# A change to a kernel

A Trainium2 kernel in Tile. Each change is traced through the code before it is run; then its result is given, and at the end why.

## The inputs

From the reference program:

~~~python
D_MODEL = 1024
BATCH = 1
SEQ = 256
DEPTH = 2
N_HEADS = 16
N_KV_HEADS = 4
HEAD_DIM = D_MODEL // N_HEADS
GROUP = N_HEADS // N_KV_HEADS
QKV_DIM = (N_HEADS + 2 * N_KV_HEADS) * HEAD_DIM
ROT_DIM = HEAD_DIM // 4
ROPE_THETA = 500000.0
MOBA_BLOCK = 256
MOBA_TOPK = 3
MOBA_QCHUNK = 16
SWA_WINDOW = 128
D_FF = 3584
N_EXPERTS = 8
TOP_K = 2
PLE_DIM = 256
LN_EPS = 1e-5
N_EVEN = (DEPTH + 1) // 2
N_ODD = DEPTH // 2
kernel_name = "moba_swa_sink_deepnorm_moe_hybrid"
_drawn_inputs = setup_inputs
def setup_inputs(seed: int = 0) -> dict:
    key = jax.random.key(seed)
    ks = jax.random.split(key, 20)
    f32 = jnp.float32
    beta = (8.0 * DEPTH) ** -0.25
    def nrm(k, shape, fan_in, scale=1.0):
        return jax.random.normal(k, shape, f32) * (scale * fan_in ** -0.5)
    x = jax.random.normal(ks[0], (BATCH, SEQ, D_MODEL), f32)
    p = jax.random.normal(ks[1], (DEPTH, BATCH, SEQ, PLE_DIM), f32)
    positions = jnp.broadcast_to(jnp.arange(SEQ, dtype=jnp.int32)[None, :], (BATCH, SEQ))
    w_qkv = nrm(ks[2], (DEPTH, D_MODEL, QKV_DIM), D_MODEL)
    w_o = nrm(ks[3], (DEPTH, N_HEADS * HEAD_DIM, D_MODEL), N_HEADS * HEAD_DIM, beta)
    ln_mix_g = 1.0 + 0.05 * jax.random.normal(ks[4], (DEPTH, D_MODEL), f32)
    ln_mix_b = 0.02 * jax.random.normal(ks[5], (DEPTH, D_MODEL), f32)
    ln_ffn_g = 1.0 + 0.05 * jax.random.normal(ks[6], (DEPTH, D_MODEL), f32)
    ln_ffn_b = 0.02 * jax.random.normal(ks[7], (DEPTH, D_MODEL), f32)
    sinks = 0.5 * jax.random.normal(ks[8], (N_ODD, N_HEADS), f32)
    w_ffn_gate = nrm(ks[9], (N_EVEN, D_MODEL, D_FF), D_MODEL)
    w_ffn_up = nrm(ks[10], (N_EVEN, D_MODEL, D_FF), D_MODEL)
    w_ffn_down = nrm(ks[11], (N_EVEN, D_FF, D_MODEL), D_FF, beta)
    w_router = nrm(ks[12], (N_ODD, D_MODEL, N_EXPERTS), D_MODEL)
    w_exp_gate = nrm(ks[13], (N_ODD, N_EXPERTS, D_MODEL, D_FF), D_MODEL)
    w_exp_up = nrm(ks[14], (N_ODD, N_EXPERTS, D_MODEL, D_FF), D_MODEL)
    w_exp_down = nrm(ks[15], (N_ODD, N_EXPERTS, D_FF, D_MODEL), D_FF, beta)
    w_ple_proj = nrm(ks[16], (DEPTH, PLE_DIM, D_MODEL), PLE_DIM, 0.5)
    w_ple_gate = nrm(ks[17], (DEPTH, D_MODEL, D_MODEL), D_MODEL)
    return {"x": x, "p": p, "positions": positions, "w_qkv": w_qkv, "w_o": w_o,
            "ln_mix_g": ln_mix_g, "ln_mix_b": ln_mix_b, "ln_ffn_g": ln_ffn_g, "ln_ffn_b": ln_ffn_b,
            "sinks": sinks, "w_ffn_gate": w_ffn_gate, "w_ffn_up": w_ffn_up, "w_ffn_down": w_ffn_down,
            "w_router": w_router, "w_exp_gate": w_exp_gate, "w_exp_up": w_exp_up, "w_exp_down": w_exp_down,
            "w_ple_proj": w_ple_proj, "w_ple_gate": w_ple_gate}
def setup_inputs(seed=0):
    import zlib
    import numpy as np
    out = dict(_drawn_inputs(seed))
    spreads = {}
    factors = {'sinks': 8.0}
    for name, (base, spread) in spreads.items():
        noise = np.random.default_rng([zlib.crc32(name.encode()), seed]).standard_normal(out[name].shape)
        drawn = base * np.exp(spread * noise) if base else spread * noise
        out[name] = __import__('jax').numpy.asarray(drawn.astype(out[name].dtype))
    for name, factor in factors.items():
        out[name] = (out[name] * factor).astype(out[name].dtype)
    return out
~~~

## The kernel

This version passes the check below.

~~~python
import math
from contextlib import ExitStack
import numpy as np
import concourse.bass as bass
import concourse.tile as tile
from concourse import mybir
from concourse._compat import with_exitstack
from concourse.masks import make_identity
F32 = mybir.dt.float32
F32R = mybir.dt.float32r
BF16 = mybir.dt.bfloat16
I32 = mybir.dt.int32
U32 = mybir.dt.uint32
AF = mybir.ActivationFunctionType
ALU = mybir.AluOpType
AX = mybir.AxisListType
PSUM = bass.MemoryType.PSUM
P = 128
D = 1024
S = 256
NT = S // P
KD = D // P
NH, NKV, DH = 16, 4, 64
NQ = NH * DH
NK = NKV * DH
QKV = NQ + 2 * NK
ROT = DH // 4
HALF = ROT // 2
THETA = 500000.0
DFF = 3584
NE = 8
PLE = 256
DEPTH = 2
EPS = 1e-5
ALPHA = (2.0 * DEPTH) ** 0.25
NEG = -1e30
CB = 512
NFC = DFF // CB
C = 128
RAW, HL = 3, 4
PIECE = 1024
@with_exitstack
def trunk(ctx: ExitStack, tc: tile.TileContext, a: dict, out: bass.AP):
    nc = tc.nc
    const = ctx.enter_context(tc.tile_pool(name="const", bufs=1))
    act = ctx.enter_context(tc.tile_pool(name="act", bufs=1))
    wraw = ctx.enter_context(tc.tile_pool(name="wraw", bufs=1))
    whl = ctx.enter_context(tc.tile_pool(name="whl", bufs=1))
    ps = ctx.enter_context(tc.tile_pool(name="ps", bufs=1, space=PSUM))
    def acc_bank(name):
        return ps.tile([P, CB], F32, tag="acc", bufs=4, name=name)
    def gu_bank(name):
        return ps.tile([P, CB], F32, tag="gu", bufs=2, name=name)
    def tr_bank(name):
        return ps.tile([P, CB], F32, tag="tr", bufs=2, name=name)
    def dram(t, offset, ap):
        return bass.AP(tensor=t.tensor, offset=t.offset + offset, ap=ap)
    rings = [(wraw, "raw", RAW, whl, "", HL)]
    turn = {"raw": 0, "hl": 0}
    def ring_slot(kind):
        n = turn[kind]
        turn[kind] += 1
        sizes = [r[:3] if kind == "raw" else r[3:] for r in rings]
        k = n % sum(z[2] for z in sizes)
        for z in sizes:
            if k < z[2]:
                return z
            k -= z[2]
    def own_ring(pool, nraw, nhl):
        rings.append((pool, "xraw", nraw, pool, "x", nhl))
        turn["raw"] = turn["hl"] = 0
    def drop_ring():
        rings.pop()
        turn["raw"] = turn["hl"] = 0
    def w_load(src, row0, nk, width, col0, cols, name, parts=1):
        pool, tag, size = ring_slot("raw")
        raw = pool.tile([P, 2048], F32, tag=tag, bufs=size, name=f"raw_{name}")
        m = nk // parts
        for i in range(parts):
            nc.sync.dma_start(
                raw[:, i * m * cols:(i + 1) * m * cols].rearrange("p (k c) -> p k c", c=cols),
                dram(src, (row0 + i * m * P) * width + col0, [[width, P], [P * width, m], [1, cols]]),
            )
        return raw, nk, cols, name
    def w_split(loaded, piece=PIECE, on=None):
        raw, nk, cols, name = loaded
        on = on or nc.vector
        pool, tag, size = ring_slot("hl")
        hi = pool.tile([P, 2048], F32R, tag=tag + "hi", bufs=size, name=f"hi_{name}")
        lo = pool.tile([P, 2048], F32R, tag=tag + "lo", bufs=size, name=f"lo_{name}")
        n = nk * cols
        for i in range(n // piece):
            cs = slice(i * piece, (i + 1) * piece)
            nc.scalar.activation(hi[:, cs], raw[:, cs], AF.Copy)
            on.tensor_tensor(lo[:, cs], raw[:, cs], hi[:, cs].bitcast(F32), op=ALU.subtract)
        return (hi[:, :n].rearrange("p (k c) -> p k c", c=cols),
                lo[:, :n].rearrange("p (k c) -> p k c", c=cols))
    def w_unit(*args, parts=1, piece=PIECE, on=None):
        return w_split(w_load(*args, parts=parts), piece, on)
    def mm3(o, xh, xl, wh, wl, start, stop):
        nc.tensor.matmul(o, xh, wh, start=start, stop=False)
        nc.tensor.matmul(o, xh, wl, start=False, stop=False)
        nc.tensor.matmul(o, xl, wh, start=False, stop=stop)
    def split_psum(hi, lo, src):
        nc.scalar.activation(hi, src, AF.Copy)
        nc.vector.tensor_tensor(lo, src, hi.bitcast(F32), op=ALU.subtract)
    x = []
    for t in range(NT):
        xt = act.tile([P, D], F32, tag=f"x{t}", name=f"x_in{t}")
        nc.sync.dma_start(xt, a["x"][0, t * P:(t + 1) * P, :])
        x.append(xt)
    ident = const.tile([P, P], F32, name="ident")
    make_identity(nc, ident)
    identb = const.tile([P, P], BF16, name="identb")
    nc.vector.tensor_copy(identb, ident)
    posi = const.tile([P, NT], I32, name="posi")
    nc.sync.dma_start(posi, a["positions"].rearrange("b (t p) -> p (b t)", p=P))
    m_own = const.tile([P, P], BF16, name="m_own")
    nc.gpsimd.memset(m_own, 0.0)
    nc.gpsimd.affine_select(m_own, m_own, pattern=[[-1, P]], compare_op=ALU.is_ge, fill=NEG,
                            base=0, channel_multiplier=1)
    m_two = []
    for i in range(DEPTH):
        m = const.tile([P, 2, P], BF16, name=f"m_two{i}")
        nc.gpsimd.memset(m, 0.0)
        if i % 2 == 1:
            nc.gpsimd.affine_select(m[:, 0, :], m[:, 0, :], pattern=[[1, P]],
                                    compare_op=ALU.is_gt, fill=NEG, base=0, channel_multiplier=-1)
        nc.gpsimd.affine_select(m[:, 1, :], m[:, 1, :], pattern=[[-1, P]],
                                compare_op=ALU.is_ge, fill=NEG, base=0, channel_multiplier=1)
        m_two.append(m)
    mhalf = const.tile([P, 1], F32, name="mhalf")
    nc.vector.memset(mhalf, -0.5)
    inv = (np.float32(1.0) / np.power(np.float32(THETA), np.arange(0, ROT, 2, dtype=np.float32) / np.float32(ROT))).astype(np.float32)
    invt = const.tile([P, NT, HALF], F32, name="invt")
    for j in range(HALF):
        nc.vector.memset(invt[:, :, j:j + 1], float(inv[j]))
    cosd = const.tile([P, NT, 2, HALF], F32, name="cosd")
    sinn = const.tile([P, NT, 2, HALF], F32, name="sinn")
    def rope_tables():
        posf = const.tile([P, NT], F32, name="posf")
        nc.vector.tensor_copy(posf, posi)
        ang = const.tile([P, NT, HALF], F32, name="ang")
        nc.vector.tensor_tensor(ang, invt, posf[:, :, None].to_broadcast([P, NT, HALF]), op=ALU.mult)
        w = [const.tile([P, NT, HALF], F32, name=f"rw{i}") for i in range(4)]
        kk, kh, kl, r = w
        magic = 12582912.0
        two_pi = 2.0 * math.pi
        def cut(v, bits):
            m, e = math.frexp(v)
            return math.ldexp(math.floor(m * 2.0 ** bits), e - bits)
        c1 = cut(two_pi, 12)
        c2 = cut(two_pi - c1, 12)
        c3 = two_pi - c1 - c2
        nc.vector.tensor_scalar(kk, ang, 1.0 / two_pi, magic, op0=ALU.mult, op1=ALU.add)
        nc.vector.tensor_scalar(kk, kk, magic, None, op0=ALU.subtract)
        nc.vector.tensor_scalar(kh, kk, 1.0 / 2048.0, magic, op0=ALU.mult, op1=ALU.add)
        nc.vector.tensor_scalar(kh, kh, magic, 2048.0, op0=ALU.subtract, op1=ALU.mult)
        nc.vector.tensor_tensor(kl, kk, kh, op=ALU.subtract)
        src = ang
        for n, cc in ((kh, c1), (kl, c1), (kh, c2), (kl, c2), (kk, c3)):
            nc.vector.scalar_tensor_tensor(r, n, -cc, src, op0=ALU.mult, op1=ALU.add)
            src = r
        lim = 3.1415925
        nc.vector.tensor_scalar(r, r, lim, -lim, op0=ALU.min, op1=ALU.max)
        nc.scalar.activation(sinn[:, :, 1, :], r, AF.Sin)
        nc.vector.tensor_scalar(sinn[:, :, 0, :], sinn[:, :, 1, :], -1.0, None, op0=ALU.mult)
        nc.vector.tensor_scalar(kk, r, -1.0, None, op0=ALU.mult)
        nc.vector.tensor_tensor(kk, kk, r, op=ALU.max)
        nc.vector.tensor_scalar(kk, kk, -1.0, math.pi / 2, op0=ALU.mult, op1=ALU.add)
        nc.scalar.activation(cosd[:, :, 0, :], kk, AF.Sin)
        nc.vector.tensor_copy(cosd[:, :, 1, :], cosd[:, :, 0, :])
    rope_tables()
    def transposed(xt, t, name):
        hi = act.tile([P, KD, P], F32R, tag="xTh", bufs=2, name=f"xTh_{name}{t}")
        lo = act.tile([P, KD, P], F32R, tag="xTl", bufs=2, name=f"xTl_{name}{t}")
        for h in range(2):
            pt = tr_bank(f"pt_{name}{t}{h}")
            for k in range(4):
                nc.tensor.transpose(pt[:, k * P:(k + 1) * P], xt[:, (4 * h + k) * P:(4 * h + k + 1) * P], ident)
            v = pt.rearrange("p (k t) -> p k t", k=4)
            split_psum(hi[:, 4 * h:4 * h + 4, :], lo[:, 4 * h:4 * h + 4, :], v)
        return hi, lo
    def ln_params(g, b, i):
        lg = act.tile([P, D], F32, tag="lng", name="lng")
        lb = act.tile([P, D], F32, tag="lnb", name="lnb")
        nc.sync.dma_start(lg, dram(g, i * D, [[0, P], [1, D]]))
        nc.sync.dma_start(lb, dram(b, i * D, [[0, P], [1, D]]))
        return lg, lb
    def layer_norm(z, lg, lb, xo, t):
        st = act.tile([P, 2, nc.vector.BN_STATS_DIM], F32, tag=f"st{t}", name="st")
        for c in range(2):
            nc.vector.bn_stats(st[:, c, :], z[:, c * CB:(c + 1) * CB])
        mv = act.tile([P, 4], F32, tag=f"mv{t}", name="mv")
        nc.vector.bn_aggr(mv[:, 0:2], st.rearrange("p a b -> p (a b)"))
        nc.vector.tensor_scalar(mv[:, 2:3], mv[:, 1:2], EPS, None, op0=ALU.add)
        nc.gpsimd.tensor_tensor(mv[:, 3:4], mv[:, 2:3], mhalf, op=ALU.pow)
        for c in range(2):
            cs = slice(c * CB, (c + 1) * CB)
            nc.vector.scalar_tensor_tensor(z[:, cs], z[:, cs], mv[:, 0:1], lg[:, cs], op0=ALU.subtract, op1=ALU.mult)
            nc.vector.scalar_tensor_tensor(xo[:, cs], z[:, cs], mv[:, 3:4], lb[:, cs], op0=ALU.mult, op1=ALU.add)
    def new_x(t, name):
        return act.tile([P, D], F32, tag=f"x{t}", name=f"{name}{t}")
    def ple_proj(i):
        pv = act.tile([P, NT, 2, P], F32, tag="z0", name=f"p{i}")
        w = act.tile([P, NT, 2, 2, P], F32R, tag="z1", name=f"pT{i}")
        nc.sync.dma_start(pv, a["p"][i, 0].rearrange("(t q) (k c) -> q t k c", t=NT, k=2))
        for t in range(NT):
            pt = tr_bank(f"plt{i}{t}")
            for k in range(2):
                nc.tensor.transpose(pt[:, k * P:(k + 1) * P], pv[:, t, k, :], ident)
            split_psum(w[:, t, 0], w[:, t, 1], pt[:, :2 * P].rearrange("p (k t) -> p k t", k=2))
        pT = [(w[:, t, 0], w[:, t, 1]) for t in range(NT)]
        src = dram(a["w_ple_proj"], i * PLE * D, [[1, 1]])
        wh, wl = w_unit(src, 0, 2, D, 0, D, f"pp{i}")
        pj = {}
        for t in range(NT):
            for c in range(2):
                b = acc_bank(f"pj{i}{t}{c}")
                for k in range(2):
                    cs = slice(c * CB, (c + 1) * CB)
                    mm3(b, pT[t][0][:, k, :], pT[t][1][:, k, :], wh[:, k, cs], wl[:, k, cs], k == 0, k == 1)
                s = act.tile([P, CB], F32, tag=f"pj{t}{c}", name=f"pj{t}{c}")
                nc.scalar.activation(s, b, AF.Copy)
                pj[t, c] = s
        return pj
    def mixer(i, x, xT):
        odd = i % 2 == 1
        with tc.tile_pool(name=f"mix{i}", bufs=1, reuse_waits="tile") as mp:
            lg, lb = ln_params(a["ln_mix_g"], a["ln_mix_b"], i)
            wq, wo = a["w_qkv"], a["w_o"]
            kT = [(mp.tile([P, 2, 2, S], F32R, name=f"kTh{h}"), mp.tile([P, 2, 2, S], F32R, name=f"kTl{h}"))
                  for h in range(2)]
            kz = [mp.tile([P, NKV, 3 * DH], F32, tag=f"kz{t}", name=f"kz{t}") for t in range(NT)]
            v = [mp.tile([P, NK], F32, tag=f"v{t}", name=f"v{t}") for t in range(NT)]
            for t in range(NT):
                nc.gpsimd.memset(kz[t], 0.0)
            if odd:
                sk = mp.tile([P, NH], F32, name="sk")
                nc.sync.dma_start(sk, dram(a["sinks"], (i // 2) * NH, [[0, P], [1, NH]]))
            def project(j):
                us = []
                for h in range(2):
                    src = dram(wq, i * D * QKV, [[1, 1]])
                    us.append(w_unit(src, h * 4 * P, 4, QKV, j * CB, CB, f"qkv{i}{j}{h}"))
                banks = []
                for t in range(NT):
                    b = gu_bank(f"qkv{i}{j}{t}")
                    for k in range(KD):
                        wh, wl = us[k // 4]
                        mm3(b, xT[t][0][:, k, :], xT[t][1][:, k, :], wh[:, k % 4, :], wl[:, k % 4, :],
                            k == 0, k == KD - 1)
                    banks.append(b)
                return banks
            def rope(xv, nh, t, name):
                tmp = mp.tile([P, 8, 2, HALF], F32, tag="rtmp", bufs=2, name="rtmp")
                r = xv[:, :, 0:ROT].rearrange("p h (a d) -> p h a d", a=2)
                for s in range(2):
                    nc.vector.tensor_tensor(
                        tmp[:, :nh, s, :], r[:, :, 1 - s, :],
                        sinn[:, t, None, s, :].to_broadcast([P, nh, HALF]), op=ALU.mult)
                for s in range(2):
                    nc.vector.tensor_tensor(
                        r[:, :, s, :], r[:, :, s, :],
                        cosd[:, t, None, s, :].to_broadcast([P, nh, HALF]), op=ALU.mult)
                nc.vector.tensor_tensor(r, r, tmp[:, :nh], op=ALU.add)
            kv = project(2)
            for t in range(NT):
                nc.vector.tensor_copy(kz[t][:, :, DH:2 * DH], kv[t][:, 0:NK].rearrange("p (g d) -> p g d", g=NKV))
                nc.scalar.activation(v[t], kv[t][:, NK:2 * NK], AF.Copy)
                rope(kz[t][:, :, DH:2 * DH], NKV, t, "k")
            for h in range(2):
                kTh, kTl = kT[h]
                for t in range(NT):
                    pt = tr_bank(f"kt{i}{h}{t}")
                    for gg in range(2):
                        for b in range(2):
                            c0 = DH if b == 0 else 0
                            nc.tensor.transpose(pt[:, (2 * gg + b) * P:(2 * gg + b + 1) * P],
                                                kz[t][:, 2 * h + gg, c0:c0 + P], ident)
                    split_psum(kTh[:, :, :, t * P:(t + 1) * P], kTl[:, :, :, t * P:(t + 1) * P],
                               pt.rearrange("p (g b t) -> p g b t", g=2, b=2))
            aTs = [(mp.tile([P, KD, P], F32R, name=f"aTh{t}"), mp.tile([P, KD, P], F32R, name=f"aTl{t}")) for t in range(NT)]
            def attend(h, t, q_bank):
                q = mp.tile([P, 8, DH], F32, tag="q", bufs=2, name="q")
                nc.scalar.activation(q.rearrange("p h d -> p (h d)"), q_bank, AF.Copy, scale=DH ** -0.5)
                rope(q, 8, t, "q")
                qTh = mp.tile([P, 4, P], F32R, tag="qTh", bufs=2, name="qTh")
                qTl = mp.tile([P, 4, P], F32R, tag="qTl", bufs=2, name="qTl")
                pt = tr_bank(f"qt{i}{h}{t}")
                for pr in range(4):
                    nc.tensor.transpose(pt[:, pr * P:(pr + 1) * P],
                                        q[:, 2 * pr:2 * pr + 2, :].rearrange("p h d -> p (h d)"), ident)
                split_psum(qTh, qTl, pt.rearrange("p (k t) -> p k t", k=4))
                nkey = (t + 1) * P
                hb = CB // nkey
                kTh, kTl = kT[h]
                PT = {}
                for bank in range(8 // hb):
                    sb = (acc_bank if h == 0 or bank >= 2 else gu_bank)(f"s{i}{h}{t}{bank}")
                    mask = m_own if t == 0 else m_two[i].rearrange("p a k -> p (a k)")
                    nc.tensor.matmul(sb, identb, mask[:, None, :].to_broadcast([P, hb, nkey]), start=True, stop=False)
                    npair = hb // 2
                    for pp in range(npair):
                        pr = bank * npair + pp
                        g = pr // 2
                        o = sb[:, pp * 2 * nkey:(pp + 1) * 2 * nkey].rearrange("p (b k) -> p b k", b=2)
                        last = pp == npair - 1
                        nc.tensor.matmul(o, qTh[:, pr, :], kTh[:, g, :, 0:nkey], start=False, stop=False)
                        nc.tensor.matmul(o, qTh[:, pr, :], kTl[:, g, :, 0:nkey], start=False, stop=False)
                        nc.tensor.matmul(o, qTl[:, pr, :], kTh[:, g, :, 0:nkey], start=False, stop=last)
                    h0 = h * 8 + bank * hb
                    s3 = sb.rearrange("p (h k) -> p h k", h=hb)
                    sm = mp.tile([P, 3, 4], F32, tag="sm", bufs=4, name="sm")
                    nm, su, rs = sm[:, 0, :hb], sm[:, 1, :hb], sm[:, 2, :hb]
                    nc.vector.tensor_reduce(nm, s3, axis=AX.X, op=ALU.max, negate=True)
                    if odd:
                        es = mp.tile([P, 4], F32, tag="es", bufs=4, name="es")
                        nc.vector.scalar_tensor_tensor(nm, sk[:, h0:h0 + hb], -1.0, nm, op0=ALU.mult, op1=ALU.min)
                        nc.vector.tensor_tensor(es[:, :hb], sk[:, h0:h0 + hb], nm, op=ALU.add)
                        nc.scalar.activation(es[:, :hb], es[:, :hb], AF.Exp)
                    pm = mp.tile([P, CB], F32, tag="pm", bufs=2, name="pm")
                    for hh in range(hb):
                        nc.scalar.activation(pm[:, hh * nkey:(hh + 1) * nkey], s3[:, hh, :], AF.Exp,
                                             bias=nm[:, hh:hh + 1], accum_out=su[:, hh:hh + 1])
                    if odd:
                        nc.vector.tensor_tensor(su, su, es[:, :hb], op=ALU.add)
                    nc.vector.reciprocal(rs, su)
                    for hh in range(hb):
                        nc.vector.tensor_scalar(pm[:, hh * nkey:(hh + 1) * nkey], pm[:, hh * nkey:(hh + 1) * nkey],
                                                rs[:, hh:hh + 1], None, op0=ALU.mult)
                    pt = tr_bank(f"pt{i}{h}{t}{bank}")
                    for b in range(4):
                        nc.tensor.transpose(pt[:, b * P:(b + 1) * P], pm[:, b * P:(b + 1) * P], ident)
                    pT = mp.tile([P, 4, P], F32, tag="pT", bufs=4, name="pT")
                    (nc.scalar.copy if bank % 2 else nc.vector.tensor_copy)(pT.rearrange("p b t -> p (b t)"), pt)
                    PT[bank] = pT
                ob = tr_bank(f"o{i}{h}{t}")
                for pr in range(4):
                    for kt in range(t + 1):
                        for b in range(2):
                            hl = 2 * pr + b
                            bank, hh = hl // hb, hl % hb
                            g = (h * 8 + hl) // 4
                            nc.tensor.matmul(ob[b * DH:(b + 1) * DH, pr * P:(pr + 1) * P],
                                             v[kt][:, g * DH:(g + 1) * DH], PT[bank][:, hh * (t + 1) + kt, :],
                                             start=kt == 0, stop=kt == t)
                split_psum(aTs[t][0][:, 4 * h:4 * h + 4, :], aTs[t][1][:, 4 * h:4 * h + 4, :],
                           ob.rearrange("p (k t) -> p k t", k=4))
            for h in range(2):
                qb = project(h)
                for t in range(NT):
                    attend(h, t, qb[t])
            pj = ple_proj(i)
            ob = {}
            src = dram(wo, i * D * D, [[1, 1]])
            us = {(h, c): w_unit(src, h * 4 * P, 4, D, c * CB, CB, f"wo{i}{h}{c}", on=nc.gpsimd) for h in range(2) for c in range(2)}
            for t in range(NT):
                for c in range(2):
                    ob[t, c] = acc_bank(f"ob{i}{t}{c}")
                for h in range(2):
                    for c in range(2):
                        wh, wl = us[h, c]
                        for k in range(4):
                            mm3(ob[t, c], aTs[t][0][:, 4 * h + k, :], aTs[t][1][:, 4 * h + k, :],
                                wh[:, k, :], wl[:, k, :], h == 0 and k == 0, h == 1 and k == 3)
            xo = []
            for t in range(NT):
                z = act.tile([P, D], F32, tag=f"z{t}", name=f"z{t}")
                for c in range(2):
                    cs = slice(c * CB, (c + 1) * CB)
                    nc.vector.scalar_tensor_tensor(z[:, cs], x[t][:, cs], ALPHA, ob[t, c], op0=ALU.mult, op1=ALU.add)
                xn = new_x(t, "xm")
                layer_norm(z, lg, lb, xn, t)
                xo.append(xn)
        return xo, pj
    def buffers(fp):
        return {k: [fp.tile([P, CB], F32, name=f"{k}{n}") for n in range(2)] for k in ("sg", "h")}
    def gate_up(hb, wg, wu, off, f, toks, name, by_token=False, on=None):
        us = {}
        for m, w in (("g", wg), ("u", wu)):
            src = dram(w, off, [[1, 1]])
            us[m] = [w_unit(src, h * 4 * P, 4, DFF, f * CB, CB, f"{m}{name}{f}{h}", on=on) for h in range(2)]
        order = [(m, n) for m in "gu" for n in range(len(toks))]
        if by_token:
            order.sort(key=lambda v: v[1])
        sg, hs = {}, {}
        for m, n in order:
            xh, xl = toks[n]
            b = gu_bank(f"{m}{name}{f}{n}")
            for k in range(KD):
                wh, wl = us[m][k // 4]
                mm3(b, xh[:, k, :], xl[:, k, :], wh[:, k % 4, :], wl[:, k % 4, :], k == 0, k == KD - 1)
            if m == "g":
                sg[n] = hb["sg"][(f + n) % 2]
                nc.scalar.activation(sg[n], b, AF.Silu)
            else:
                hs[n] = hb["h"][(f + n) % 2]
                nc.vector.tensor_tensor(hs[n], b, sg[n], op=ALU.mult)
        return hs
    def h_parts(fp, hv, name, bufs=2):
        pt = tr_bank(f"ht{name}")
        for j in range(4):
            nc.tensor.transpose(pt[:, j * P:(j + 1) * P], hv[:, j * P:(j + 1) * P], ident)
        return h_split(fp, pt, bufs)
    def h_gathered(fp, hs, pe, name, bufs=2):
        pt = tr_bank(f"hg{name}")
        for j in range(4):
            for t in range(NT):
                nc.tensor.matmul(pt[:, j * P:(j + 1) * P], hs[t][:, j * P:(j + 1) * P], pe[t].bitcast(F32),
                                 start=t == 0, stop=t == NT - 1)
        return h_split(fp, pt, bufs)
    def h_split(fp, pt, bufs):
        hh = fp.tile([P, 4, P], F32R, tag="hTh", bufs=bufs, name="hTh")
        hl = fp.tile([P, 4, P], F32R, tag="hTl", bufs=bufs, name="hTl")
        split_psum(hh, hl, pt.rearrange("p (k t) -> p k t", k=4))
        return hh, hl
    def down_units(wd, off, f, name, by_col=False):
        src = dram(wd, off, [[1, 1]])
        if by_col:
            return [w_unit(src, f * CB, 4, D, c * CB, CB, f"d{name}{f}{c}") for c in range(2)]
        return [w_unit(src, f * CB + h * 2 * P, 2, D, 0, D, f"d{name}{f}{h}") for h in range(2)]
    def down(ob, parts, us, f, by_col=False):
        hh, hl = parts
        steps = [(k, c) for k in range(4) for c in range(2)]
        if by_col:
            steps.sort(key=lambda v: v[1])
        for k, c in steps:
            cs = slice(c * CB, (c + 1) * CB)
            if by_col:
                wh, wl = (v[:, k, :] for v in us[c])
            else:
                wh, wl = (v[:, k % 2, cs] for v in us[k // 2])
            mm3(ob[c], hh[:, k, :], hl[:, k, :], wh, wl, f == 0 and k == 0, f == NFC - 1 and k == 3)
    def residual(x, ob, t):
        z = act.tile([P, D], F32, tag=f"z{t}", name=f"z{t}")
        for c in range(2):
            cs = slice(c * CB, (c + 1) * CB)
            nc.vector.scalar_tensor_tensor(z[:, cs], x[t][:, cs], ALPHA, ob[c], op0=ALU.mult, op1=ALU.add)
        return z
    def dense_ffn(i, x, xT):
        j = i // 2
        off = j * D * DFF
        lg, lb = ln_params(a["ln_ffn_g"], a["ln_ffn_b"], i)
        with tc.tile_pool(name=f"ffn{i}", bufs=1, reuse_waits="tile") as fp:
            own_ring(fp, 1, 2)
            hb = buffers(fp)
            ob = [[acc_bank(f"fo{i}{t}{c}") for c in range(2)] for t in range(NT)]
            prev = None
            for f in range(NFC):
                hs = gate_up(hb, a["w_ffn_gate"], a["w_ffn_up"], off, f, xT, f"f{i}", f in (0, NFC - 1))
                if prev is not None:
                    us = down_units(a["w_ffn_down"], off, f - 1, f"f{i}")
                    for t in range(NT):
                        down(ob[t], prev[t], us, f - 1)
                prev = [h_parts(fp, hs[t], f"{i}{f}{t}", 3) for t in range(NT)]
            us = down_units(a["w_ffn_down"], off, NFC - 1, f"f{i}")
            xo = []
            for t in range(NT):
                down(ob[t], prev[t], us, NFC - 1)
                z = residual(x, ob[t], t)
                xn = new_x(t, "xf")
                layer_norm(z, lg, lb, xn, t)
                xo.append(xn)
            drop_ring()
        return xo
    iota1 = const.tile([P, C], F32, name="iota1")
    nc.gpsimd.iota(iota1, pattern=[[1, C]], base=1, channel_multiplier=0, allow_small_or_imprecise_dtypes=True)
    iota8 = const.tile([P, NE], F32, name="iota8")
    nc.gpsimd.iota(iota8, pattern=[[1, NE]], base=0, channel_multiplier=0, allow_small_or_imprecise_dtypes=True)
    before = const.tile([P, P], BF16, name="before")
    nc.gpsimd.memset(before, 1.0)
    nc.gpsimd.affine_select(before, before, pattern=[[1, P]], compare_op=ALU.is_gt, fill=0.0,
                            base=0, channel_multiplier=-1)
    ones = const.tile([P, P], BF16, name="ones")
    nc.gpsimd.memset(ones, 1.0)
    def router_parts(j):
        wr = const.tile([P, KD, NE], F32, name="wr")
        nc.sync.dma_start(wr, a["w_router"][j].rearrange("(k p) e -> p k e", p=P))
        wrh = const.tile([P, KD, NE], F32R, name="wrh")
        wrl = const.tile([P, KD, NE], F32R, name="wrl")
        nc.scalar.activation(wrh, wr, AF.Copy)
        nc.vector.tensor_tensor(wrl, wr, wrh.bitcast(F32), op=ALU.subtract)
        return wrh, wrl
    def route(i, xT, rp, wrh, wrl):
        j = i // 2
        gates, pos1, selb = [], [], []
        pl = tr_bank("rl")
        for k in range(KD):
            for t in range(NT):
                o = pl[:NE, t * P:(t + 1) * P]
                nc.tensor.matmul(o, wrh[:, k, :], xT[t][0][:, k, :], start=k == 0 and t == 0, stop=False)
                nc.tensor.matmul(o, wrl[:, k, :], xT[t][0][:, k, :], start=False, stop=False)
                nc.tensor.matmul(o, wrh[:, k, :], xT[t][1][:, k, :], start=False, stop=k == KD - 1 and t == 1)
        lT = rp.tile([NE, NT * P], F32, name="lT")
        nc.vector.tensor_copy(lT, pl[:NE, :NT * P])
        pq = tr_bank("rt")
        for t in range(NT):
            nc.tensor.transpose(pq[:, t * P:t * P + NE], lT[:, t * P:(t + 1) * P], ident[:NE, :NE])
        for t in range(NT):
            lgt = rp.tile([P, NE], F32, name=f"lgt{t}")
            nc.vector.tensor_copy(lgt, pq[:, t * P:t * P + NE])
            mx = rp.tile([P, 8], F32, name=f"mx{t}")
            ix = rp.tile([P, 8], U32, name=f"ix{t}")
            nc.vector.max_with_indices(out_max=mx, out_indices=ix, in_=lgt)
            ixf = rp.tile([P, 2], F32, name=f"ixf{t}")
            nc.vector.tensor_copy(ixf, ix[:, 0:2])
            w = rp.tile([P, 4], F32, name=f"w{t}")
            nc.vector.tensor_tensor(w[:, 0:1], mx[:, 1:2], mx[:, 0:1], op=ALU.subtract)
            nc.scalar.activation(w[:, 1:2], w[:, 0:1], AF.Exp)
            nc.vector.tensor_scalar(w[:, 0:1], w[:, 1:2], 1.0, None, op0=ALU.add)
            nc.vector.reciprocal(w[:, 2:3], w[:, 0:1])
            nc.vector.tensor_tensor(w[:, 3:4], w[:, 1:2], w[:, 2:3], op=ALU.mult)
            oh = rp.tile([P, 2, NE], F32, name=f"oh{t}")
            for s in range(2):
                nc.vector.tensor_scalar(oh[:, s, :], iota8, ixf[:, s:s + 1], None, op0=ALU.is_equal)
            sb = rp.tile([P, NE], BF16, name=f"sb{t}")
            nc.vector.tensor_tensor(sb, oh[:, 0, :], oh[:, 1, :], op=ALU.add)
            g = rp.tile([P, NE], F32, name=f"g{t}")
            nc.vector.tensor_scalar(g, oh[:, 0, :], w[:, 2:3], None, op0=ALU.mult)
            nc.vector.scalar_tensor_tensor(g, oh[:, 1, :], w[:, 3:4], g, op0=ALU.mult, op1=ALU.add)
            gates.append(g)
            selb.append(sb)
            pp = tr_bank(f"pp{t}")
            nc.tensor.matmul(pp[:, :NE], before, sb, start=True, stop=t == 0)
            if t == 1:
                nc.tensor.matmul(pp[:, :NE], ones, selb[0], start=False, stop=True)
            p1 = rp.tile([P, NE], F32, name=f"p1{t}")
            nc.vector.scalar_tensor_tensor(p1, pp[:, :NE], 1.0, sb, op0=ALU.add, op1=ALU.mult)
            pos1.append(p1)
        pc = tr_bank("cnt")
        for t in range(NT):
            nc.tensor.matmul(pc[:, :NE], ones, selb[t], start=t == 0, stop=t == NT - 1)
        most = rp.tile([P, 1], F32, name="most")
        nc.vector.tensor_reduce(most, pc[:, :NE], axis=AX.X, op=ALU.max)
        mosti = rp.tile([P, 1], I32, name="mosti")
        nc.vector.tensor_copy(mosti, most)
        return gates, pos1, mosti
    def first_chunk(i, xT, hb):
        off = (i // 2) * NE * D * DFF
        return gate_up(hb, a["w_exp_gate"], a["w_exp_up"], off, 0, xT, "e0", True)
    def moe(i, x, xT, router):
        j = i // 2
        y = [act.tile([P, D], F32, tag=f"z{t}", name=f"y{t}") for t in range(NT)]
        with tc.tile_pool(name=f"route{i}", bufs=1, reuse_waits="tile") as rp:
            own_ring(rp, 2, 1)
            gates, pos1, most = route(i, xT, rp, *router)
            xs = []
            for t in range(NT):
                nc.scalar.mul(y[t], x[t], ALPHA)
                hi = rp.tile([P, D], F32R, name=f"xhi{t}")
                lo = rp.tile([P, D], F32R, name=f"xlo{t}")
                nc.scalar.activation(hi, x[t], AF.Copy)
                nc.vector.tensor_tensor(lo, x[t], hi.bitcast(F32), op=ALU.subtract)
                xs.append((hi, lo))
            hb = {}
            for t, n in enumerate(("sg", "h")):
                b = act.tile([P, 2, CB], F32, tag=f"x{t}", name=n)
                hb[n] = [b[:, 0, :], b[:, 1, :]]
            first = first_chunk(i, xT, hb)
            def gather(fp, e, p1):
                pe = []
                for t in range(NT):
                    q = fp.tile([P, C], F32R, tag=f"pe{t}", bufs=2, name=f"pe{t}")
                    nc.vector.tensor_scalar(q, iota1, p1[t][:, e:e + 1], None, op0=ALU.is_equal)
                    pe.append(q)
                out2 = []
                for s in range(2):
                    g = act.tile([P, KD, P], F32R, tag=("xTh", "xTl")[s], bufs=2, name=f"xe{s}_{e}")
                    for h in range(2):
                        pg = tr_bank(f"pg{e}{s}{h}")
                        for k in range(4):
                            ks = slice((4 * h + k) * P, (4 * h + k + 1) * P)
                            for t in range(NT):
                                nc.tensor.matmul(pg[:, k * C:(k + 1) * C], xs[t][s][:, ks], pe[t],
                                                 start=t == 0, stop=t == NT - 1)
                        dst = g[:, 4 * h:4 * h + 4, :].rearrange("p k t -> p (k t)")
                        if s == 0:
                            nc.scalar.activation(dst, pg, AF.Copy)
                        else:
                            nc.vector.tensor_copy(dst, pg)
                    out2.append(g)
                pt = tr_bank(f"ppt{e}")
                for t in range(NT):
                    nc.tensor.transpose(pt[:, t * P:(t + 1) * P], pe[t].bitcast(F32), ident)
                peT = fp.tile([P, NT, P], F32R, tag="peT", bufs=2, name="peT")
                nc.scalar.activation(peT.rearrange("p a b -> p (a b)"), pt[:, :NT * P], AF.Copy)
                return out2[0], out2[1], peT, pe
            def scatter(fp, e, ob, peT):
                for c in range(2):
                    oh = fp.tile([P, CB], F32R, tag="oh", bufs=1, name="oh")
                    ol = fp.tile([P, CB], F32R, tag="ol", bufs=1, name="ol")
                    split_psum(oh, ol, ob[c])
                    for t in range(NT):
                        sp = tr_bank(f"sp{e}{c}{t}")
                        nc.tensor.matmul(sp, peT[:, t, :], oh, start=True, stop=False)
                        nc.tensor.matmul(sp, peT[:, t, :], ol, start=False, stop=True)
                        cs = slice(c * CB, (c + 1) * CB)
                        nc.vector.scalar_tensor_tensor(y[t][:, cs], sp, gates[t][:, e:e + 1], y[t][:, cs],
                                                       op0=ALU.mult, op1=ALU.add)
            def experts(fp, p1, name, first=None, lean=False):
                got = {0: gather(fp, 0, p1)}
                prev = None
                pend = None
                def finish(prev):
                    pe, pf, parts, ob = prev
                    end = (pe, pf) == (NE - 1, NFC - 1)
                    us = down_units(a["w_exp_down"], (j * NE + pe) * D * DFF, pf, f"{name}{pe}", end)
                    down(ob, parts, us, pf, end)
                    return (pe, ob) if pf == NFC - 1 else None
                for e in range(NE):
                    xh, xl = got[e][:2]
                    off = (j * NE + e) * D * DFF
                    ob = [acc_bank(f"eo{name}{e}{c}") for c in range(2)]
                    for f in range(NFC):
                        ready = first if e == 0 and f == 0 else None
                        if ready is None:
                            hs = gate_up(hb, a["w_exp_gate"], a["w_exp_up"], off, f, [(xh, xl)], f"{name}{e}",
                                         on=nc.gpsimd if first is not None and e == 0 and f == 1 else None)
                        if pend is not None:
                            scatter(fp, pend[0], pend[1], got[pend[0]][2])
                            pend = None
                        if prev is not None:
                            pend = finish(prev)
                        if ready is None:
                            parts = h_parts(fp, hs[0], f"{name}{e}{f}", 1 if lean else 2)
                        else:
                            parts = h_gathered(fp, ready, got[e][3], f"{name}{e}{f}")
                        prev = (e, f, parts, ob)
                        if f == 3 and e + 1 < NE:
                            got[e + 1] = gather(fp, e + 1, p1)
                pend = finish(prev)
                scatter(fp, pend[0], pend[1], got[pend[0]][2])
            with tc.tile_pool(name=f"moe{i}", bufs=1, reuse_waits="tile") as fp:
                lg, lb = ln_params(a["ln_ffn_g"], a["ln_ffn_b"], i)
                experts(fp, pos1, "e", first)
            kept = rings[:]
            drop_ring()
            loads = ple_gate_loads(i)
            us = [w_split(next(loads))]
            ahead = [next(loads) for _ in range(2)]
            with tc.If(nc.values_load(most[0:1, 0:1], min_val=0, max_val=S) > C):
                with tc.tile_pool(name=f"more{i}", bufs=1) as fp:
                    rings[:] = [kept[1]]
                    turn["raw"] = turn["hl"] = 0
                    pos2 = []
                    for t in range(NT):
                        q = fp.tile([P, NE], F32, name=f"pos2{t}")
                        nc.vector.tensor_scalar(q, pos1[t], float(C), None, op0=ALU.subtract)
                        pos2.append(q)
                    experts(fp, pos2, "m", lean=True)
                    rings[:] = kept[:1]
                    turn["raw"] = turn["hl"] = 0
            xo = []
            for t in range(NT):
                xn = new_x(t, "xf")
                layer_norm(y[t], lg, lb, xn, t)
                xo.append(xn)
            us += [w_split(w, on=g) for w, g in zip(ahead + list(loads), (nc.vector, nc.gpsimd, nc.vector))]
        return xo, us
    def ple_gate_loads(i):
        src = dram(a["w_ple_gate"], i * D * D, [[1, 1]])
        for c in range(2):
            for h in range(2):
                yield w_load(src, h * 4 * P, 4, D, c * CB, CB, f"pg{i}{c}{h}")
    def ple(i, x, xT, pj, us, emit):
        for t in range(NT):
            for c in range(2):
                cs = slice(c * CB, (c + 1) * CB)
                b = acc_bank(f"pg{i}{t}{c}")
                for k in range(KD):
                    wh, wl = us[2 * c + k // 4]
                    mm3(b, xT[t][0][:, k, :], xT[t][1][:, k, :], wh[:, k % 4, :], wl[:, k % 4, :], k == 0, k == KD - 1)
                s = act.tile([P, CB], F32, tag=f"z{t}", name="sig")
                nc.scalar.activation(s, b, AF.Sigmoid)
                nc.vector.tensor_tensor(s, s, pj[t, c], op=ALU.mult)
                nc.vector.tensor_tensor(x[t][:, cs], s, x[t][:, cs], op=ALU.add)
                if emit:
                    nc.sync.dma_start(out[0, t * P:(t + 1) * P, cs], x[t][:, cs])
    xT = [transposed(x[t], t, "a") for t in range(NT)]
    for i in range(DEPTH):
        last = i == DEPTH - 1
        if i % 2:
            router = router_parts(i // 2)
        x, pj = mixer(i, x, xT)
        xT = [transposed(x[t], t, f"b{i}") for t in range(NT)]
        if i % 2 == 0:
            x = dense_ffn(i, x, xT)
            us = [w_split(w) for w in ple_gate_loads(i)]
        else:
            x, us = moe(i, x, xT, router)
        xT = [transposed(x[t], t, f"c{i}") for t in range(NT)]
        ple(i, x, xT, pj, us, last)
        if not last:
            xT = [transposed(x[t], t, f"d{i}") for t in range(NT)]
_INS = ["x", "p", "positions", "w_qkv", "w_o", "ln_mix_g", "ln_mix_b", "ln_ffn_g", "ln_ffn_b", "sinks",
        "w_ffn_gate", "w_ffn_up", "w_ffn_down", "w_router", "w_exp_gate", "w_exp_up", "w_exp_down",
        "w_ple_proj", "w_ple_gate"]
def kernel(**inputs):
    import concourse.bacc as _bacc
    from concourse.bass_utils import run_bass_kernel_spmd as _run
    nc = _bacc.Bacc("TRN2", target_bir_lowering=False, num_devices=1)
    arrays, aps = {}, {}
    for name in _INS:
        v = np.ascontiguousarray(inputs[name])
        arrays[f"in_{name}_dram"] = v
        aps[name] = nc.dram_tensor(f"in_{name}_dram", v.shape, mybir.dt.from_np(v.dtype), kind="ExternalInput").ap()
    out = nc.dram_tensor("out_0_dram", (1, S, D), F32, kind="ExternalOutput").ap()
    with tile.TileContext(nc) as tc:
        trunk(tc, aps, out)
    r = _run(nc, [arrays], core_ids=[0])
    return r.results[0]["out_0_dram"]
~~~

## The check

Each version is built for the chip and then run in the instruction-level simulator with its race detector on. The run must end, and the outputs must be finite and agree with the reference within bounds. A version can fail by a data race, a semaphore race, a deadlock, NaN or inf, wrong values, a read of memory that it has not written, or a refusal by the build. The simulator fills memory that was never written with NaN and refuses most reads of bytes that still belong to an earlier tile. Tile gives a tile its slot at its first write; tiles of one tag take their slots in the order in which the code first writes them, while other ready work may be reordered; a deadlock over slots is found when the kernel is built.

## Change 1, to the kernel above

~~~diff
--- before.py
+++ after.py
@@ -39,6 +39,8 @@
 C = 128
 RAW, HL = 3, 4
 PIECE = 1024
+PJ_AT = (0, 1)
+WO_ON = ()
 @with_exitstack
 def trunk(ctx: ExitStack, tc: tile.TileContext, a: dict, out: bass.AP):
     nc = tc.nc
@@ -351,14 +353,15 @@
                 qb = project(h)
                 for t in range(NT):
                     attend(h, t, qb[t])
-            pj = ple_proj(i)
             ob = {}
             src = dram(wo, i * D * D, [[1, 1]])
-            us = {(h, c): w_unit(src, h * 4 * P, 4, D, c * CB, CB, f"wo{i}{h}{c}", on=nc.gpsimd) for h in range(2) for c in range(2)}
+            us = {(h, c): w_unit(src, h * 4 * P, 4, D, c * CB, CB, f"wo{i}{h}{c}", on=nc.gpsimd if (h, c) in WO_ON else None) for h in range(2) for c in range(2)}
             for t in range(NT):
                 for c in range(2):
                     ob[t, c] = acc_bank(f"ob{i}{t}{c}")
                 for h in range(2):
+                    if (t, h) == PJ_AT:
+                        pj = ple_proj(i)
                     for c in range(2):
                         wh, wl = us[h, c]
                         for k in range(4):
~~~

### Trace

1. Diff in order.
   - Hunk 1 adds `PJ_AT = (0, 1)` and `WO_ON = ()`, Python constants that touch no memory.
   - Hunk 2a removes `pj = ple_proj(i)` from before the output projection.
   - Hunk 2b gives each `wo` unit `on=nc.gpsimd if (h, c) in WO_ON else None`. It affects the writer of the `lo` tiles.
   - Hunk 2c calls `ple_proj(i)` inside the `t`/`h` loop at (0, 1). It touches tags `z0`, `z1`, `tr`, `acc`, `raw`, `hi`, `lo` and `pj{t}{c}`.

2. `WO_ON`. The tuple is empty, so `on` is None for all four units and `on = on or nc.vector` selects VectorE. Its operands are `lo[:, cs], raw[:, cs], hi[:, cs].bitcast(F32)`, all in SBUF, and the default `w_unit` path already takes this form. The subtraction and its values are unchanged. Closed.

3. Name `pj`. The loop visits (0,0), (0,1), (1,0), (1,1). The test holds once, at (0,1), so `return xo, pj` finds it bound, and its four SBUF tiles have their own tags. Closed.

4. Tags `z0` and `z1`. `pv` and `w` are written at (0,1). `z = act.tile(... tag=f"z{t}")` comes after the whole projection loop, so the order pv, z0 and w, z1 remains. Nothing read between them holds an older z tile. Closed.

5. Tag `acc`, 4 slots. Is there room? At (0,1), `ob[0,0]` and `ob[0,1]` are open groups that have received h=0 and still need h=1. Two slots remain for the four `pj` banks. Each `pj` bank is released by `nc.scalar.activation(s, b, AF.Copy)`, which depends on nothing later. Slots come from a free pool, so pj00 and pj01 can pass theirs on to pj10 and pj11. The open groups sit in their own banks: the Trainium skill's PSUM page says a group's first matmul clears written bits only over its own 2 KiB bank, so the `pj` starts leave the partial sums alone. Under free-pool allocation this place closes.

6. Tags `hi` and `lo`. During the mixer, `rings` holds only `(wraw, "raw", RAW, whl, "", HL)`; the rings from `own_ring` exist only inside `dense_ffn` and `moe`, each dropped there. So `ring_slot("hl")` always returns `(whl, "", 4)`, giving tags `hi` and `lo` with four slots each.
   - The dict `us` runs first: (0,0), (0,1), (1,0), (1,1). Each writes one `hi` and one `lo`: four tiles, four slots.
   - Each is `nk * cols` = 4 * 512 = 2048 elements, a full slot.
   - `ple_proj` then calls `wh, wl = w_unit(src, 0, 2, D, 0, D, f"pp{i}")`, a fifth `hi` and fifth `lo` tile of 2 * 1024 = 2048 elements.

7. Can one of the four be released before the fifth is needed? The reads are `wh, wl = us[h, c]`, executed for both t=0 and t=1. us[0,0] and us[0,1] are read at (0,0) and again at (1,0). us[1,0] and us[1,1] are read at (0,1) and again at (1,1). Every last read therefore belongs to t=1, and no slot is free until some t=1 matmuls have run.

8. Could t=1 run ahead of `ple_proj`, since ready work may be reordered? The t=1 matmuls first write `ob[1,0]` and `ob[1,1]`, tag `acc`. In code order those follow the four `pj` banks of the same tag, and first writes of one tag keep code order. So `ob[1,0]` cannot receive its slot until pj00 through pj11 have been first written.

9. What do the `pj` banks need? `mm3(b, ..., wh[:, k, cs], wl[:, k, cs], ...)` reads the fifth `hi` and `lo`. These are written by `nc.scalar.activation(hi[:, cs], raw[:, cs], AF.Copy)` and the following subtract, which need a slot. The cycle is: fifth `hi` waits for a `wo` slot; that slot waits for t=1 matmuls; these wait for `ob[1,*]`; `ob[1,*]` waits for the `pj` banks; those wait for the fifth `hi`. It closes already at i=0.

10. Contrast with the old placement. There `ple_proj` took its one pair before the `wo` units, and its four `pj` groups depended on no `wo` unit. The fourth `wo` unit could take the slot once those groups ended. The move removes exactly that.

11. Other places. The `raw` tile is freed by its own split. The `tr` banks inside `ple_proj` are drained by `split_psum` with no later dependency. Both are harmless.

12. Weighing. Engine choice, names, z tags and PSUM banks close. The weight ring does not: five pairs must be live in four slots, whatever the schedule. The forecast is a slot deadlock in layer 0, found when the kernel is built, before any value can be computed.

Verdict before the run: it deadlocks (chance of passing: 3 in 100).

### Result

The version deadlocked.

~~~text
DeadlockException: Deadlock detected!
Tile lng_1092 (needed by I-1094, InstDMACopy from kernel.py::189) is waiting for a slot of tag 'lng' (without tag= or offset=, a tile's tag is its name) of pool 'act' (bufs=1); all of that tag's slots are held by lng_184.
Tile lnb_1093 (needed by I-1095, InstDMACopy from kernel.py::190) is waiting for a slot of tag 'lnb' (without tag= or offset=, a tile's tag is its name) of pool 'act' (bufs=1); all of that tag's slots are held by lnb_185.
Tile hi_pp0_913 (needed by I-915, InstActivation from kernel.py::96) is waiting for a slot of tag 'hi' of pool 'whl' (bufs=4); all of that tag's slots are held by hi_wo000_842, hi_wo001_850, hi_wo010_858, hi_wo011_866.
Tile raw_uf000_1123 (needed by I-1124, InstDMACopy from kernel.py::82) is waiting for a slot of tag 'raw' of pool 'wraw' (bufs=3); all of that tag's slots are held by raw_gf000_1107, raw_gf001_1115, raw_pp0_911.
If the tiles on a line above must be live at the same time, raise bufs= for their tag or give some of them another tag.
  line 712, in kernel: with tile.TileContext(nc) as tc:
~~~

## Trying a fix

Steps 6 to 9 found this fault: "hi_pp0_913" is the fifth pair, and the holders "hi_wo000_842", "hi_wo001_850", "hi_wo010_858" and "hi_wo011_866" fill "bufs=4". A repair can leave `ple_proj` a slot at (0, 1); splitting the h=1 units after that call does so and keeps `PJ_AT`.

~~~diff
--- before.py
+++ after.py
@@ -356,5 +356,5 @@
             ob = {}
             src = dram(wo, i * D * D, [[1, 1]])
-            us = {(h, c): w_unit(src, h * 4 * P, 4, D, c * CB, CB, f"wo{i}{h}{c}", on=nc.gpsimd if (h, c) in WO_ON else None) for h in range(2) for c in range(2)}
+            us = {}
             for t in range(NT):
                 for c in range(2):
@@ -363,4 +363,7 @@
                     if (t, h) == PJ_AT:
                         pj = ple_proj(i)
+                    if t == 0:
+                        for c in range(2):
+                            us[h, c] = w_unit(src, h * 4 * P, 4, D, c * CB, CB, f"wo{i}{h}{c}", on=nc.gpsimd if (h, c) in WO_ON else None)
                     for c in range(2):
                         wh, wl = us[h, c]
~~~

The `hi` and `lo` order becomes wo00, wo01, pp, wo10, wo11. Four fit; wo11 takes the pair of pp once the `pj` matmuls end, and these need no later unit. In `acc`, ob00 and ob01 stay open while four `pj` banks pass through the other two slots and drain into their own SBUF tiles. The `z0` and `z1` order is unchanged, and all four units exist before t=1. The remaining risk is a second fault that the deadlock hid; none is visible. Chance of passing: 93 in 100.

The patched version passed the check.

The run confirms that building the h=1 units after `ple_proj` removes the slot cycle and that the values stay within bounds; the patched version was not run on a chip. The patch cures the fault for the check and keeps `PJ_AT` and `WO_ON`. The `hi` and `lo` tiles of the h=1 units are first written after those of `pp`, as they were before change 1.

## Why change 1 failed

The rule that decides the case is that a tile beyond a tag's slots waits for a release, and that first writes of one tag keep code order. The message confirms the wait on `hi`. It prints no wait on `acc`; that link, which closes the cycle, comes from the code and the slot-order rule. The `lng`, `lnb` and `uf000` lines are later work of `dense_ffn` queued behind.

Before the change, `ple_proj` took its pair ahead of the `wo` units, so the tile that had to wait was one that the `pj` groups do not read.

On a chip. The build stops while the instructions are being ordered, so no program exists and nothing reaches a chip.

The trace in hindsight. Steps 6 to 9 decided it, and they hold. The result bears out step 7: the holders are the four `wo` tiles. The `raw_pp0` slot that step 11 calls harmless appears as held, because its split is the blocked I-915, so it is a consequence. The patched version passed, so the check shows no second fault in it.

To carry over. When a call that takes a ring slot moves past other units of that ring, count the tiles live across it against the slots, and check whether their last readers stand behind the moved call, by a data dependency or through another tag's first-write order.
